# A change to a kernel

A Trainium2 kernel in raw Bass. Each change is traced through the code before it is run; then its result is given, and at the end why.

## The inputs

From the reference program:

~~~python
D_MODEL = 1024
BATCH = 1
SEQ = 1024
DEPTH = 1
DEC_BATCH = 8
DEC_SEQ = 8
PAST_LEN = 1024
PAGE_SIZE = 128
N_BRANCH = 3
BRANCH_W = 512
CONV_W = BRANCH_W
CONV_K = 31
HG_HEADS = 4
HG_DK = 128
HG_DV = 128
HG_CHUNK = 64
ATT_HEADS = 8
ATT_HD = 64
Q_BLOCK = 128
PEER_HEADS = 8
N_KEYS = 128
N_EXPERTS = N_KEYS * N_KEYS
PEER_DK = 256
PEER_TOPK = 16
PEER_BLOCK = 128
FORGET_BIAS_INIT = 3.0
EPS = 1e-6
GATE_FLOOR = 1e-20
MASK_VALUE = -1e30
IN_SIZES = (2 * CONV_W, HG_HEADS * HG_DK, HG_HEADS * HG_DK, HG_HEADS * HG_DV, HG_HEADS * HG_DV,
            ATT_HEADS * ATT_HD, ATT_HEADS * ATT_HD, ATT_HEADS * ATT_HD, ATT_HEADS, N_BRANCH * D_MODEL)
IN_COLS = sum(IN_SIZES)
kernel_name = 'hybrid_conv_hgrn2_fox_peer_step'
~~~

The reference program's inputs, by name, type and shape:

~~~text
x_prompt: float32 [1, 1024, 1024]
x_sample: float32 [8, 8, 1024]
cache_k: float32 [1, 80, 128, 8, 64]
cache_v: float32 [1, 80, 128, 8, 64]
cache_logf: float32 [1, 80, 128, 8]
state_conv: float32 [1, 8, 30, 512]
state_hgrn: float32 [1, 8, 4, 128, 128]
page_table: int32 [8, 8]
norm1_g: float32 [1, 1024]
w_in: float32 [1, 1024, 7688]
conv_dw: float32 [1, 31, 512]
conv_db: float32 [1, 512]
conv_ln_g: float32 [1, 512]
conv_ln_b: float32 [1, 512]
hg_lb_logits: float32 [1, 512]
hg_norm_g: float32 [1, 128]
att_fb: float32 [1, 8]
w_branch: float32 [1, 3, 512, 1024]
w_out: float32 [1, 1024, 1024]
norm2_g: float32 [1, 1024]
peer_wq: float32 [1, 1024, 2048]
peer_keys: float32 [1, 8, 2, 128, 128]
peer_u: float32 [1, 16384, 1024]
peer_v: float32 [1, 16384, 1024]
final_g: float32 [1024]
~~~

## The kernel

This version passes the check below. Parts that the changes do not touch are left out, as marked.

~~~python
from contextlib import ExitStack
import numpy as np
import concourse.bass as bass
from concourse import mybir
F32, I32, U32 = mybir.dt.float32, mybir.dt.int32, mybir.dt.uint32
ALU, ACT, AX = mybir.AluOpType, mybir.ActivationFunctionType, mybir.AxisListType
P = 128
D = 1024
KD = D // P
SEQ, DB, DT = 1024, 8, 8
NS = DB * DT
T = SEQ + NS
NT = 9
# ... lines 14 to 24 left out
def after(n):
    return n + 1
# ... lines 27 to 34 left out
    def __init__(self, nc, ctx, psum=None):
        self.nc, self.ctx, self.psum, self.banks, self.sems, self.start = nc, ctx, psum, 0, [], []
        ctx.callback(self.clear)
    def sb(self, name, shape, dt=F32):
        return self.ctx.enter_context(self.nc.sbuf_tensor(name, shape, dt))
    def bank(self, name, banks=1):
# ... lines 41 to 64 left out
def stage_norm(nc, io, keep):
    with ExitStack() as ctx:
# ... lines 67 to 72 left out
        consts, sumsq, std, recip, scaled, turned, stored = (
# ... lines 74 to 108 left out
        def _(pe):
            pe.wait_ge(consts, after(48))
            for t in range(NT):
                pe.wait_ge(scaled, after(t + 1))
                if t >= 4:
                    pe.wait_ge(stored, after(t - 3))
# ... lines 115 to 117 left out
def stage_hgrn(nc, io, keep):
    with ExitStack() as ctx:
# ... lines 120 to 129 left out
        at = [m.sb(f"h_at{u}", [P, P]) for u in range(2)]
# ... lines 131 to 156 left out
        def _(sp):
            sp.dma_start(reset[:, :], io["c_reset"].partition_broadcast(P)).then_inc(consts, 16)
            sp.dma_start(masks[:, :, :], io["c_levels"]).then_inc(consts, 16)
            sp.dma_start(batch[:, :], io["c_batch"]).then_inc(consts, 16)
            sp.dma_start(lb[:, 0, :], io["hg_lb"]).then_inc(consts, 16)
            sp.dma_start(gain[:, :], io["hg_norm"]).then_inc(consts, 16)
# ... lines 163 to 176 left out
        def _(pe):
            pe.wait_ge(pool_done, after(1))
            with pe.Fori(0, 4) as i:
# ... lines 180 to 198 left out
                def scores(t):
# ... lines 200 to 213 left out
                    pe.transpose(p_turn[0:n, 0:P], ke[:, cols], keep["ident"][:, :]).then_inc(turn, 1)
                scores(0)
                pe.wait_ge(v_ok, after(3 * i + 3))
                for t in range(NT):
                    n = P if t < NT - 1 else NS
                    if t < NT - 1:
# ... lines 220 to 229 left out
                        for c in range(2):
                            pe.wait_ge(st_ok, after(17 * i + 2 * t + c + 1))
                            pe.matmul(p_o[:, c * 64:c * 64 + 64], state[:, (2 * t + c) % 4, :], qe[:, t * P + c * 64:t * P + c * 64 + 64],
                                      start=False, stop=(c == 1), skip_group_check=True).then_inc((s0_used, o_ps)[c], 1)
# ... lines 234 to 253 left out
        def _(act):
            act.wait_ge(consts, after(80))
            with act.Fori(0, 4) as i:
                act.wait_ge(y_ok, after(i))
# ... lines 258 to 273 left out
                for c in range(3):
                    act.wait_ge(v_z, after(3 * i + c + 1))
                    if c < 2:
                        act.activation(v[:, 4 * c:4 * c + 4, :], pz[3 + c][:, :].rearrange("p (a n) -> p a n", a=4), ACT.Copy).then_inc(v_ok, 1)
                    else:
                        act.activation(v[0:NS, 8, :], pz[5][0:NS, 0:P], ACT.Copy).then_inc(v_ok, 1)
# ... lines 280 to 282 left out
                for t in range(NT):
# ... lines 284 to 287 left out
                    act.activation(keT[0:n, t % 2, :], p_turn[0:n, 0:P], ACT.Copy).then_inc(turned, 1)
                    act.wait_ge(o_ps, after(NT * i + t + 1))
                    act.activation(o[:, t * P:t * P + n], p_o[:, 0:n], ACT.Copy).then_inc(o_ok, 1)
# ... lines 291 to 297 left out
        def _(dve):
            lk = Link(dve, link)
            dve.wait_ge(consts, after(80))
# ... lines 301 to 309 left out
            with dve.Fori(0, 4) as i:
                dve.wait_ge(f_ok, after(3 * i + 3))
                dve.tensor_scalar(f[:, :], f[:, :], lb[:, 6, bass.ds(i, 1)], lb[:, 5, bass.ds(i, 1)], ALU.mult, ALU.add).then_inc(tmp_ok, 1)
                dve.wait_ge(tmp_ok, after(2 * i + 1))
                dve.tensor_scalar(lf[:, :], f[:, :], 1e-20, None, ALU.max).then_inc(fm_ok, 1)
                dve.tensor_scalar(k[:, :], f[:, :], -1.0, 1.0, ALU.mult, ALU.add).then_inc(k_ok, 1)
                dve.wait_ge(lf_ok, after(i + 1))
                dve.tensor_tensor_scan(b[:, :], reset[:, :], lf[:, :], 0.0, ALU.mult, ALU.add).then_inc(b_ok, 1)
# ... lines 318 to 342 left out
                def pick(t):
# ... lines 344 to 352 left out
                    dve.tensor_reduce(at[t % 2][0:n, 0:n], picked[0:n, first:, 0:n].rearrange("p l t -> p t l"), AX.X, ALU.add).then_inc(at_ok, 1)
                pick(0)
                for t in range(NT):
                    if t < NT - 1:
                        for c in range(2):
# ... lines 358 to 364 left out
                            dve.scalar_tensor_tensor(state[:, (2 * t + c + 1) % 4, :], state[:, (2 * t + c) % 4, :], decay[:, end:end + 1],
                                                     p_ds[c][:, 0:P], ALU.mult, ALU.add).then_inc(st_ok, 1)
                        pick(t + 1)
                    else:
                        dve.wait_ge(v_ok, after(3 * i + 3))
# ... lines 370 to 389 left out
                last.then_inc(y_ok, 1)
RING = 6
HEADS, TOPK = 8, 16
EXPERTS = HEADS * TOPK
# ... lines 394 to 408 left out
    def wait(self, back=0):
# ... lines 410 to 418 left out
class Plan:
    def __init__(self, g, start, conv, merge, tap, out, query):
        self.g, self.start, self.tap = g, start, tap
        self.tiles = [(j, 3 * g + j, P if 3 * g + j < 8 else NS) for j in range(3)]
# ... lines 423 to 425 left out
        self.units, self.at = [], start
# ... lines 427 to 446 left out
        self.at = max(self.at, self.one("L", 1).slot + 8)
# ... lines 448 to 464 left out
    def add(self, kind, n, step):
# ... lines 466 to 474 left out
        self.tiles = 3 if g < 2 else 2
# ... lines 476 to 500 left out
PLAN0, PLAN1 = Plan(0, START + 20, 10, 8, 20, 5, 4), Plan(1, FOX1.end, 4, 3, 12, 3, 3)
SAMPLE = PLAN1.end + 6
FOX2 = FoxPlan(2, SAMPLE + DB * BATCH + 14, 7, 3)
FOXES, PLANS = (FOX0, FOX1, FOX2), (PLAN0, PLAN1, Plan(2, FOX2.end, 4, 3, 11, 3, 2))
# ... lines 505 to 510 stand in the diff
    first = CHOOSE.get(t, 14)
    return slots_to(max(t - 1, 0)) + first + (at - 14) * (118 - first) // 104
def stage_experts(nc, io, keep):
    with ExitStack() as ctx:
        m = Place(nc, ctx, keep["psum"])
        ident, xT, branch, groups = keep["ident"], keep["xT"], keep["branch"], keep["groups"]
        ring = m.sb("p_ring", [P, RING, 2 * D])
# ... lines 518 to 524 stand in the diff
        pos_f, e_f = m.sb("p_pos_f", [P, HEADS, TOPK]), m.sb("p_e_f", [P, 2, HEADS, TOPK])
        w, idx = m.sb("p_w", [P, 2, EXPERTS]), m.sb("p_idx", [P, 2, EXPERTS], U32)
        wsum, iota = m.sb("p_wsum", [P, HEADS, 1]), m.sb("p_iota", [P, TOPK])
        hid, gl, act_w = m.sb("p_hid", [P, RING]), m.sb("p_gl", [P, RING]), m.sb("p_act_w", [P, RING])
        stat, stat_f = m.sb("t_stat", [P, 3, 2]), m.sb("p_stat_f", [P, 2])
        wst = [m.sb(f"t_w{u}", [P, 12 * P]) for u in range(3)]
        tmp = m.sb("t_tmp", [P, 6 * GW])
        th, qT, s_ev = ([tmp[:, (2 * x + u) * GW:(2 * x + u + 1) * GW] for u in range(2)] for x in range(3))
        tails, taps, ln, mean_w = m.sb("c_tails", [P, 4, HALO]), m.sb("c_taps", [P, 4, CONV_K + 1]), m.sb("c_ln", [P, 2, 4]), m.sb("c_mean_w", [P, P])
        acc = [m.bank(f"p_acc{u}", 2) for u in range(2)]
# ... lines 535 to 537 left out
        scratch = [ring[:, :, :].rearrange("p r n -> p (r n)"), groups[0], groups[1]]
# ... lines 539 to 545 left out
        hT, hx = xT, groups[2][0:NS, 16 * 320:16 * 320 + D].rearrange("p (k n) -> p k n", k=KD)
# ... lines 547 to 556 left out
        lfc, c_all = tmp[0:64, 0:W], tmp[0:64, W:2 * W + NS]
        nmax, rsum, rinv = m.sb("g_nmax", [P, 1]), m.sb("g_rsum", [P, 1]), m.sb("g_rinv", [P, 1])
        sps = m.psum[:, 2048:2048 + W + NS]
        po, pt_new = m.psum[:, 3136:3264], m.psum[:, 3264:3392]
        c_new, q_new, k_new, v_new = keep["c_new"], keep["q_new"], keep["k_new"], keep["v_new"]
        own, other = (slice(0, 64), slice(64, P)), (slice(64, P), slice(0, 64))
        heads, causal, fb = m.sb("f_heads", [P, 2, 8]), m.sb("f_causal", [P, P]), m.sb("f_fb", [P, 1])
        lf_tok = m.sb("f_lf_tok", [P, NT, 8])
        fnmax, frsum, frinv = m.sb("f_nmax", [P, 2]), m.sb("f_rsum", [P, 2]), m.sb("f_rinv", [P, 2])
        w_fox, w_af = [groups[1][:, 3072:4096], groups[1][:, 6144:7168], groups[2][:, 2560:3584]], hbuf
        af = cs = xn[:, :, :].rearrange("p u n -> p (u n)")[:, 0:T]
        e1 = kbias = cand[:, :, :, :].rearrange("p a b c -> p (a b c)")[:, 0:T]
        lf = groups[2][:, 5120:5120 + T]
        def fox_parts(plan):
            g, n, keys = plan.g, plan.full, plan.off + plan.full
# ... lines 572 to 577 left out
            cuts = [flat[:, at + sum(sizes[:x]):at + sum(sizes[:x + 1])] for x in range(13)]
# ... lines 579 to 585 left out
        row_loaded = [m.sem(f"p_row_loaded{n}") for n in range(RING)]
        w_loaded = [m.sem(f"t_w_loaded{u}") for u in range(3)]
        (x_loaded, s_loaded, h_loaded, halo_loaded) = (m.sem("p_" + x + "_loaded") for x in "x s h halo".split())
        xnb_loaded = [m.sem(f"p_xnb_loaded{u}") for u in range(2)]
        k_loaded, v_loaded = [m.sem(f"g_k{u}_loaded") for u in range(2)], m.sem("g_v_loaded")
        lf_loaded = [m.sem(f"g_lf_loaded{n}") for n in range(PAGES)]
# ... lines 592 to 600 stand in the diff
        (mean_set, tanh_ok, glu_ok, c_link, tails_ps, tail_ok, mean_ps, cen_ok, sq_ok, var_ps, std_ok, rec_ok, nrm_ok, sw_ok) = (
            m.sem("c_" + x) for x in "mean_set tanh_ok glu_ok c_link tails_ps tail_ok mean_ps cen_ok sq_ok var_ps std_ok rec_ok nrm_ok sw_ok".split())
        (idx_tmp, lf_ok, zeroed, c_ok, cn_ok, bk_ok, bq0, bq_ok, qr_ok, sc_ps, max_ok, exp_ok, ri_ok, diag_ok, ta_ps, tb_ps, ta_ok, tb_ok, tn_ok,
         pv, o_ok) = (
            m.sem("g_" + x) for x in (
                "idx_tmp lf_ok zeroed c_ok cn_ok bk_ok bq0 bq_ok qr_ok sc_ps max_ok exp_ok ri_ok diag_ok ta_ps tb_ps ta_ok tb_ok tn_ok pv o_ok").split())
        fw_loaded = [m.sem(f"f_w{u}_loaded") for u in range(3)]
        (af_loaded, fk_loaded, fvl_loaded, fc_loaded) = (m.sem("f_" + x + "_loaded") for x in "af k v c".split())
        (f_consts, af_z, af_ok, e1_ok, lf_ok2, cs_ok, kbias_ok, lft, lft_ok, cs_stored, f_stored, fq_z, fk_z, fv_z, fq_ok, fk_ok, fv_ok,
         fkt_ps, fkt_ok, fbq_ok, fs_ps, fmax, fexp, fri, fdiag, fta_ps, ftb_ps, fta_ok, ftb_ok, fpv, fo_ok, new_ok, knew_ok) = (
            m.sem("f_" + x) for x in (
                "consts af_z af_ok e1_ok lf_ok cs_ok kbias_ok lft lft_ok cs_stored stored q_z k_z v_z q_ok k_ok v_ok kt_ps kt_ok bq_ok "
                "s_ps max exp ri diag ta_ps tb_ps ta_ok tb_ok pv o_ok new_ok knew_ok").split())
# ... lines 614 to 618 left out
        def chunk_of(plan, unit):
            return FIRST[plan.g] + sum(2 if x.kind == "C" else 1 for x in plan.filled[:unit.z])
# ... lines 621 to 648 left out
        def released(sp, k):
            g = sum(k >= x for x in BASES[1:])
# ... lines 651 to 679 left out
        def fox_stores(g, i):
            return (0, 30, 50)[g] + (7, 5, 2)[g] * i + (2 if g == 0 and i else 0)
        def fox_sp(sp, plan):
# ... lines 683 to 692 left out
            else:
# ... lines 694 to 698 left out
                sp.wait_ge(f_stored, after(16 * fox_stores(g, 0)))
# ... lines 700 to 703 left out
            for i in range(4):
# ... lines 705 to 723 left out
                if g < 2:
                    for hh in range(2):
                        sp.dma_start(io["kT_scratch"][i * P + hh * 64:i * P + hh * 64 + 64, off:end], kf[hh][own[hh], off:end]).then_inc(f_stored, 16)
                    sp.dma_start(io["v_scratch"].rearrange("(t p) c -> p t c", p=P)[:, 3 * g:3 * g + nt, rows(i)],
                                 vf[:, 3 * g:3 * g + nt, :]).then_inc(f_stored, 16)
                for src, name in ((vf[:, 3 * g:3 * g + nt, :], "new_v"), (kt[:, 0:nt, :], "new_k")):
                    sp.dma_start(io[name + "_prompt"].rearrange("a b (t p) h d -> p (a b t) (h d)", p=P)[:, 3 * g:3 * g + nt, rows(i)],
                                 src).then_inc(f_stored, 16)
                if g == 0:
                    for src, name in ((v_new[:, rows(i)], "new_v"), (k_tok_s[:, rows(i)], "new_k")):
                        sp.dma_start(io[name + "_sample"].rearrange("a b t h d -> (a b t) (h d)")[:, rows(i)], src).then_inc(f_stored, 16)
                if g == 0 and i == 0:
                    sp.wait_ge(lft_ok, after(2))
                    with nc.allow_non_contiguous_dma(reason="8 values per token"):
                        sp.dma_start(io["new_logf_prompt"].rearrange("a b (t p) h -> p (a b t) (h)", p=P), lf_tok[:, 0:8, :]).then_inc(f_stored, 16)
                        sp.dma_start(io["new_logf_sample"].rearrange("a b t h -> (a b t) h"), lf_tok[0:NS, 8, :]).then_inc(f_stored, 16)
# ... lines 740 to 805 left out
        def fox_pe(pe, plan):
# ... lines 807 to 809 left out
            def scores(i, n):
# ... lines 811 to 826 left out
                pe.matmul(wide[:, t * P:(t + 1) * P], ident[:, :], causal[:, :], start=False, stop=True,
                          skip_group_check=True).then_inc(fs_ps, 1)
            def turn(i, n, half):
# ... lines 830 to 840 left out
                last.then_inc((fta_ps, ftb_ps)[half], 1)
# ... lines 842 to 877 left out
        def fox_act(act, plan):
# ... lines 879 to 881 left out
            def turned(i, n, half):
# ... lines 883 to 885 left out
                act.wait_ge((fta_ps, ftb_ps)[half], after((u, plan.long_before(i, n))[half] + 1))
                act.wait_ge(fpv, after(max(u - (1 if plan.twice else 0), 0)))
                end = (t + 1) * P
                if half == 0:
                    act.activation(ptf[x][:, 0:min(end, 512)], pb[2][:, 0:min(end, 512)], ACT.Copy).then_inc(fta_ok, 1)
                else:
                    act.activation(ptf[x][:, 512:end], pb[2][:, 0:end - 512], ACT.Copy).then_inc(ftb_ok, 1)
# ... lines 893 to 901 left out
            if g == 0:
# ... lines 903 to 910 left out
                act.activation(e1[:, :], e1[:, :], ACT.Exp, scale=-1.0).then_inc(e1_ok, 1)
                act.wait_ge(e1_ok, after(2))
                act.activation(e1[:, :], e1[:, :], ACT.Ln, bias=1.0).then_inc(e1_ok, 1)
            for i in range(4):
# ... lines 915 to 917 left out
                if g == 0:
                    act.activation(q_new[:, i, :], pb[0][:, GW:GW + NS], ACT.Copy, scale=0.125).then_inc(new_ok, 1)
# ... lines 920 to 925 left out
                act.wait_ge(f_stored, after(16 * fox_stores(g, i)))
                if g == 0:
                    act.activation(v_new[:, rows(i)], pb[2][0:NS, 3 * P:4 * P], ACT.Copy).then_inc(new_ok, 1)
                act.activation(vf[:, 3 * g:3 * g + nt, :], pb[2][:, 0:full].rearrange("p (t c) -> p t c", t=nt), ACT.Copy).then_inc(fv_ok, 1)
                if g == 0 and i == 0:
                    act.wait_ge(lft, after(1))
                    act.activation(lf_tok[:, 0:8, :], banks[0][3].rearrange("p (t h) -> p t h", t=8)[:, :, 0:8], ACT.Copy).then_inc(lft_ok, 1)
                    act.activation(lf_tok[0:NS, 8, :], banks[0][0][0:NS, 0:8], ACT.Copy).then_inc(lft_ok, 1)
# ... lines 934 to 952 left out
        def fox_dve(dve, plan):
# ... lines 954 to 961 left out
            def shares(i, n):
# ... lines 963 to 968 left out
                dve.tensor_scalar(df[x], ident[:, :], frinv[:, x:x + 1], None, ALU.mult).then_inc(fdiag, 1)
# ... lines 970 to 973 left out
            if g == 0:
# ... lines 975 to 985 left out
                dve.tensor_scalar(kbias[:, :], cs[:, :], row_coef[:, 0:1], row_coef[:, 1:2], ALU.mult, ALU.add).then_inc(kbias_ok, 1)
# ... lines 987 to 990 left out
            for i in range(4):
# ... lines 992 to 1002 left out
                dve.wait_ge(f_stored, after(16 * fox_stores(g, i)))
# ... lines 1004 to 1034 left out
        def trunk_sp(sp, plan):
            g = plan.g
            if g == 2:
                for i in range(2):
                    yield plan.start - 2
                    sp.wait_ge(fo_ok, after(32))
                    sp.wait_ge(f_stored, after(16 * 58))
# ... lines 1042 to 1102 left out
        def units_pe(pe, plan):
            g, n = plan.g, plan.width
            for unit in plan.units:
# ... lines 1106 to 1136 left out
                elif unit.kind == "T":
# ... lines 1138 to 1142 left out
                    pe.transpose(gate[0:NS, P:2 * P], glu_s, ident[:, :]).then_inc(tails_ps, 1)
# ... lines 1144 to 1207 left out
        def units_act(act, plan):
            g, n = plan.g, plan.width
            for unit in plan.units:
                if unit.kind in "CM":
# ... lines 1212 to 1218 left out
                    if unit.kind == "M":
                        act.activation(out, banks[g][unit.gate][:, 0:n], ACT.Tanh, scale=0.5).then_inc(th_ok, 1)
                    else:
                        act.activation(out, banks[g][unit.gate][:, 0:n], ACT.Tanh, scale=0.5).then_inc(tanh_ok, 1)
                        act.wait_ge(tanh_ok, after(4 * g + unit.n + 1))
                        act.activation(out, out, ACT.Copy, scale=0.5, bias=0.5).then_inc(th_ok, 1)
                elif unit.kind == "T":
# ... lines 1226 to 1228 left out
                    act.activation(tail_s[:, unit.n * P:(unit.n + 1) * P], banks[g][unit.gate][0:NS, P:2 * P], ACT.Copy).then_inc(tail_ok, 1)
# ... lines 1230 to 1237 left out
        def swish_act(act, plan):
            g = plan.g
            yield plan.one("L", 1).slot + 6
            if g == 0:
                act.wait_ge(consts, after(16 * CONSTS))
            act.wait_ge(nrm_ok, after(g + 1))
            for i in range(4):
                act.activation(branch[g][:, i, :], branch[g][:, i, :], ACT.Silu, scale=ln[:, 0, i:i + 1], bias=ln[:, 1, i:i + 1]).then_inc(sw_ok, 1)
        def rest_act(act, plan):
            g, n = plan.g, plan.width
            def turned(j, t, nj):
                yield plan.norm + 3 * j + 8
                act.wait_ge(xt_ps, after(3 * g + j + 1))
                act.activation(xnT[g][:, :, j * P:j * P + nj], pairs[g][j % 2].rearrange("p (k n) -> p k n", k=KD)[:, :, 0:nj], ACT.Copy).then_inc(xt_ok, 1)
            for j, t, nj in plan.tiles:
# ... lines 1253 to 1260 left out
                act.activation(stat[0:nj, j, 1:2], stat[0:nj, j, 0:1], ACT.Sqrt, scale=1.0 / D, bias=keep["eps"][0:nj, 0:1]).then_inc(sd_ok, 1)
# ... lines 1262 to 1264 left out
            def s_copy(c):
# ... lines 1266 to 1271 left out
                if first:
                    act.activation(s[:, c, :], banks[g][2 + c % 2][:, 0:P], ACT.Copy).then_inc(s_part, 1)
                if plan.full < GW:
                    act.activation(s_ev[c % 2][0:NS, 2 * P:GW], banks[g][2 + c % 2][0:NS, 2 * P:GW], ACT.Copy).then_inc(s_part, 1)
                act.activation(s_ev[c % 2][:, first:plan.full], banks[g][2 + c % 2][:, first:plan.full], ACT.Copy).then_inc(s_ok, 1)
            for c in range(16):
# ... lines 1278 to 1280 left out
                act.activation(qT[c % 2][:, 0:n], banks[g][c % 2][:, 0:n], ACT.Copy).then_inc(q_ok, 1)
# ... lines 1282 to 1284 left out
        def units_dve(dve, ch, plan):
            g, n = plan.g, plan.width
            for unit in plan.of("M"):
# ... lines 1288 to 1294 left out
                if nb == 1:
                    dve.scalar_tensor_tensor(to, gate, 1.0, value, ALU.add, ALU.mult).then_inc(mg_ok, 1)
                else:
# ... lines 1298 to 1300 left out
                    dve.tensor_tensor(to, to, gate, ALU.add).then_inc(mg_ok, 1)
        def conv_ops(g):
            return (0, 132, 264, 524)[g]
        def conv_dve(dve, ch, plan):
            g, n, full = plan.g, plan.width, plan.full
            for i in range(4):
# ... lines 1307 to 1309 left out
                if i == 0 and g:
                    dve.wait_ge(h_stored, after(16 * 3 * g))
                    dve.wait_ge(f_stored, after(16 * (50, 58)[g - 1]))
# ... lines 1313 to 1334 left out
                if g == 0 and i == 0:
                    dve.wait_ge(consts, after(16 * CONSTS))
# ... lines 1337 to 1358 left out
        def rest_dve(dve, plan):
            g, n = plan.g, plan.width
            for cc in range(8):
# ... lines 1362 to 1365 left out
                if plan.full < GW:
                    to = hx[0:NS, cc, :]
                    dve.scalar_tensor_tensor(to, banks[g][cc % 4][0:NS, 2 * P:GW], 0.5, to, ALU.mult, ALU.add).then_inc(res_part, 1)
                to = hT[g][:, cc, 0:plan.full]
                dve.scalar_tensor_tensor(to, banks[g][cc % 4][:, 0:plan.full], 0.5, to, ALU.mult, ALU.add).then_inc(res_ok, 1)
            for j, t, nj in plan.tiles:
                yield plan.norm + 3 * j + 3
                if g == 0 and j == 0:
                    dve.wait_ge(consts, after(16 * CONSTS))
# ... lines 1375 to 1379 left out
        def choose_sp(sp, t, u):
# ... lines 1381 to 1385 left out
            if t >= 2:
                sp.wait_ge(dot_ok, after(slots_to(t - 1)))
            sp.dma_start(xn[:, u, :], io["xn_scratch"][t * P:(t + 1) * P, :]).then_inc(xnb_loaded[u], 16)
            if t:
                yield choose_at(t, 12)
                if t >= 2:
                    sp.wait_ge(acc_ps, after(t - 1))
                for half in range(2):
                    sp.wait_ge(s_stored[half], after(16 * s_stored_by(g, 16)))
                sp.wait_ge(idx_ok, after(t))
# ... lines 1396 to 1409 left out
            ch.wait()
            ch(dve.max_index(ind[:, 8:16], val[:, 8:16], values))
            yield
        def choose_dve(dve, ch, t, u):
            yield choose_at(t, 14)
            if t:
                dve.wait_ge(s_loaded, 16 * t)
            ch.wait()
            ch(dve.memset(sv[:, :, :], 0.0))
            for c in range(16):
                if t == 0:
                    dve.wait_ge(s_part, after(c + 1))
                for n, _ in enumerate(top16(dve, ch, s[:, c, :], sv[:, c, :], si[:, c, :])):
                    yield choose_at(t, 14 + (5 * c + n + 1) * 50 // 80)
# ... lines 1424 to 1426 left out
            ch(dve.tensor_tensor(cand[:, :, :, :], pairs[:, :, 0, :].unsqueeze(3).broadcast_to(shape),
                                 pairs[:, :, 1, :].unsqueeze(2).broadcast_to(shape), ALU.add))
            yield choose_at(t, 66)
            for hd in range(HEADS):
                for n, _ in enumerate(top16(dve, ch, cand[:, hd, :, :].rearrange("p a b -> p (a b)"), top[:, hd, :], pos[:, hd, :])):
                    yield choose_at(t, 66 + (5 * hd + n + 1) * 24 // 40)
            for half in range(2):
                yield choose_at(t, 91 + 8 * half)
                ch.wait()
                if half == 0:
# ... lines 1437 to 1442 left out
                yield choose_at(t, 93 + 8 * half)
# ... lines 1444 to 1446 left out
                yield choose_at(t, 95 + 8 * half)
                of_half = si_f[:, :, :].rearrange("p (h s) k -> p h s k", s=2)[:, :, half, :]
                ch.wait()
                ch(dve.tensor_tensor(cand[:, :, :, :], cand[:, :, :, :], of_half.unsqueeze(2).broadcast_to(shape), ALU.mult))
                yield choose_at(t, 97 + 8 * half)
                ch.wait()
                ch(dve.tensor_reduce(e_f[:, half, :, :], cand[:, :, :, :], AX.X, ALU.add))
            yield choose_at(t, 107)
            ch.wait()
            ch(dve.scalar_tensor_tensor(e_f[:, 0, :, :], e_f[:, 0, :, :], float(P), e_f[:, 1, :, :], ALU.mult, ALU.add))
            ch.wait()
            dve.tensor_copy(idx[:, u, :].rearrange("p (h k) -> p h k", h=HEADS), e_f[:, 0, :, :]).then_inc(idx_ok, 1)
            wv = w[:, u, :].rearrange("p (h k) -> p h k", h=HEADS)
            dve.tensor_tensor(wv, top[:, :, :], top[:, :, 0:1].broadcast_to([P, HEADS, TOPK]), ALU.subtract).then_inc(wd_ok, 1)
            yield choose_at(t, 113)
            dve.wait_ge(we_ok, after(t + 1))
            dve.tensor_reduce(wsum[:, :, :], wv, AX.X, ALU.add).then_inc(w_ok, 1)
            dve.wait_ge(w_ok, after(3 * t + 1))
            dve.reciprocal(wsum[:, :, :], wsum[:, :, :]).then_inc(w_ok, 1)
            dve.wait_ge(w_ok, after(3 * t + 2))
            dve.tensor_tensor(wv, wv, wsum[:, :, :].broadcast_to([P, HEADS, TOPK]), ALU.mult).then_inc(w_ok, 1)
            if t == 8:
                dve.wait_ge(idx_ok, after(t + 1))
                dve.wait_ge(w_ok, after(3 * t + 3))
                for x in (idx, w):
                    dve.tensor_copy(x[NS:P, u, 0:EXPERTS // 2], x[NS:P, u, EXPERTS // 2:EXPERTS]).then_inc(halved, 1)
        def choose_act(act, t, u):
            yield choose_at(t, 110)
            act.wait_ge(wd_ok, after(t + 1))
            act.activation(w[:, u, :], w[:, u, :], ACT.Exp).then_inc(we_ok, 1)
        def finish_sp(sp, t, u, n):
            base = slots_to(t + 1)
# ... lines 1479 to 1486 stand in the diff
            sp.dma_start(y, hbuf[0:n, :]).then_inc(stored, 16)
# ... lines 1488 to 1494 stand in the diff
            act.activation(hbuf[0:n, :], acc[u][0:n, :], ACT.Square, accum_out=stat_f[0:n, 0:1]).then_inc(fss, 1)
            act.wait_ge(fss, after(t + 1))
            act.activation(stat_f[0:n, 1:2], stat_f[0:n, 0:1], ACT.Sqrt, scale=1.0 / D, bias=keep["eps"][0:n, 0:1]).then_inc(fsd, 1)
        def finish_pe(pe, t, u, n):
            yield slots_to(t + 1) + 7
# ... lines 1500 to 1507 stand in the diff
                                     start=False, stop=(k % 4 == 3 and part == P // n - 1), is_transpose=True, skip_group_check=True)
            last.then_inc(acc_ps, 1)
        def finish_dve(dve, t, u, n):
            yield slots_to(t + 1) + 13
            dve.wait_ge(fsd, after(t + 1))
            dve.reciprocal(stat_f[0:n, 1:2], stat_f[0:n, 1:2]).then_inc(frs, 1)
            dve.wait_ge(frs, after(t + 1))
            dve.scalar_tensor_tensor(hbuf[0:n, :], acc[u][0:n, :], stat_f[0:n, 1:2], gain_f[0:n, :], ALU.mult, ALU.mult).then_inc(y_ok, 1)
# ... lines 1516 to 1552 left out
        def sample_pe(pe):
            for b in range(DB):
# ... lines 1555 to 1579 left out
                for half in range(2):
                    yield at + 12 + half
                    pe.wait_ge(diag_ok, after(b + 1))
                    pe.wait_ge(*((tb_ok, after(b)), (ta_ok, after(b + 1)))[half])
# ... lines 1584 to 1588 left out
                    last.then_inc((ta_ps, tb_ps)[half], 1)
# ... lines 1590 to 1605 left out
        def sample_act(act):
            for b in range(DB):
# ... lines 1608 to 1613 left out
                for half in range(2):
                    yield at + 13 + half
                    act.wait_ge((ta_ps, tb_ps)[half], after(b + 1))
                    act.wait_ge(pv, after(b))
                    act.activation(pT[:, 4 * half:4 * half + 4, :], pb[3].rearrange("p (n r) -> p n r", n=4), ACT.Copy).then_inc((ta_ok, tb_ok)[half], 1)
                act.activation(pT[0:NS, 8, :], pt_new[0:NS, :], ACT.Copy).then_inc(tn_ok, 1)
        def sample_dve(dve):
            for b in range(DB):
# ... lines 1622 to 1631 left out
                dve.tensor_scalar(diag, ident[:, :], rinv[:, 0:1], None, ALU.mult).then_inc(diag_ok, 1)
# ... lines 1633 to 1640 left out
        def prepare(dve, b):
# ... lines 1642 to 1652 left out
            dve.tensor_tensor_scan(c_all[:, 0:W], ones[0:64, 0:1].broadcast_to([64, W]), lfc, 0.0, ALU.mult, ALU.add).then_inc(c_ok, 1)
            dve.wait_ge(c_ok, after(b + 1))
            dve.tensor_scalar(c_all[:, W:W + NS], c_new[:, :], c_all[:, W - 1:W], None, ALU.add).then_inc(cn_ok, 1)
# ... lines 1656 to 1661 left out
            dve.tensor_tensor(bias_q, bias_q, sel[:, 0, :], ALU.add).then_inc(bk_ok, 1)
            yield at
            dve.wait_ge(bk_ok, after(b + 1))
            dve.tensor_scalar(c_all, c_all, row_coef[0:64, 0:1], row_coef[0:64, 1:2], ALU.mult, ALU.add).then_inc(bq_ok, 1)
# ... lines 1666 to 1668 left out
        def _(sp):
            first = [Pace(fox_sp(sp, FOX0)), Pace(trunk_sp(sp, PLANS[0]))]
            for dst, src in ((gain2, "norm2_g"), (gain_f, "final_g"), (pages, "page_table")):
                sp.dma_start(dst[:, :], io[src].partition_broadcast(P)).then_inc(consts, 16)
            for dst, src in ((iota, "c_iota16"), (taps, "conv_taps"), (ln, "conv_ln"), (lane, "c_lane"), (sel, "c_sel"), (mask_new, "c_mask")):
                sp.dma_start(dst[:], io[src]).then_inc(consts, 16)
# ... lines 1675 to 1678 left out
            Pace(choose_sp(sp, 0, 0)).to(EXPERTS)
            trunk = [Pace(fox_sp(sp, FOX1)), Pace(trunk_sp(sp, PLANS[1])), Pace(sample_sp(sp)), Pace(fox_sp(sp, FOX2)), Pace(trunk_sp(sp, PLANS[2]))]
            ends = []
            for t, u, n, slots in tiles():
                work = trunk + ends + ([Pace(choose_sp(sp, t + 1, 1 - u))] if t < 8 else [])
                for c in range(slots):
                    for x in work:
                        x.to(slots_to(t) + c)
                ends = [Pace(finish_sp(sp, t, u, n))]
            ends[0].to(slots_to(9) + EXPERTS)
            sp.wait_ge(stored, after(16 * TILES))
            sp.wait_ge(tails_stored, after(16 * (2 + DB)))
            sp.wait_ge(f_stored, after(16 * 58))
        @block.gpsimd
        def _(pool):
# ... lines 1694 to 1699 left out
            for t, u, n, slots in tiles():
                if t < 8:
                    pool.wait_ge(idx_ok, after(t + 1))
                else:
                    pool.wait_ge(halved, after(2))
# ... lines 1705 to 1711 stand in the diff
        @block.tensor
        def _(pe):
            first = [Pace(fox_project(pe, FOX0)), Pace(fox_pe(pe, FOX0)), Pace(units_pe(pe, PLANS[0])), Pace(rest_pe(pe, PLANS[0]))]
            for at in range(START, 0):
# ... lines 1716 to 1718 left out
                     Pace(fox_project(pe, FOX2)), Pace(fox_pe(pe, FOX2)), Pace(units_pe(pe, PLANS[2])), Pace(rest_pe(pe, PLANS[2]))]
            ends = []
            for t, u, n, slots in tiles():
                if t >= 2:
# ... lines 1723 to 1734 stand in the diff
            ends[0].to(slots_to(9) + EXPERTS)
        @block.scalar
        def _(act):
            first = [Pace(fox_act(act, FOX0)), Pace(units_act(act, PLANS[0])), Pace(swish_act(act, PLANS[0])), Pace(rest_act(act, PLANS[0]))]
# ... lines 1739 to 1741 left out
            Pace(choose_act(act, 0, 0)).to(EXPERTS)
# ... lines 1743 to 1745 left out
            for t, u, n, slots in tiles():
                if t < 8:
                    act.wait_ge(w_ok, after(3 * t + 3))
                else:
                    act.wait_ge(halved, after(2))
                work = ends + trunk + ([Pace(choose_act(act, t + 1, 1 - u))] if t < 8 else [])
                for c in range(slots):
                    at = slots_to(t) + c
                    g = at % RING
                    act.wait_ge(dot_ok, after(at + 1))
# ... lines 1756 to 1764 stand in the diff
            ends[0].to(slots_to(9) + EXPERTS)
        @block.vector
        def _(dve):
            ch, t_ch, c_ch, g_ch = Chain(dve, link), Chain(dve, t_link), Chain(dve, c_link), Chain(dve, idx_tmp)
            first = [Pace(fox_dve(dve, FOX0)), Pace(units_dve(dve, t_ch, PLANS[0])), Pace(conv_dve(dve, c_ch, PLANS[0])), Pace(rest_dve(dve, PLANS[0]))]
            for at in range(START, 0):
                for x in first:
                    x.to(at)
            Pace(choose_dve(dve, ch, 0, 0)).to(EXPERTS)
            dve.wait_ge(zeroed, after(1))
            dve.wait_ge(s_stored[0], after(16 * 8))
            dve.wait_ge(s_stored[1], after(16 * 8))
            g_ch(dve.tensor_copy(pages_f, pages[:, :]))
            g_ch(dve.tensor_copy(lane_f[:, :], lane[:, :]))
            g_ch.wait()
            g_ch(dve.tensor_scalar(idx_f, pages_f, 8.0, lane_f[:, 1:2], ALU.mult, ALU.add))
            g_ch.wait()
# ... lines 1782 to 1786 left out
            for t, u, n, slots in tiles():
                work = ends + trunk + ([Pace(choose_dve(dve, ch, t + 1, 1 - u))] if t < 8 else [])
                dve.wait_ge(xnb_loaded[u], 16 * (t // 2 + 1))
                for c in range(slots):
                    at = slots_to(t) + c
                    g = at % RING
# ... lines 1793 to 1798 stand in the diff
            ends[0].to(slots_to(9) + EXPERTS)
OUTPUTS = (
    ("y_prompt", (1, SEQ, D)), ("y_sample", (DB, DT, D)),
    ("new_k_prompt", (1, 1, SEQ, 8, 64)), ("new_v_prompt", (1, 1, SEQ, 8, 64)), ("new_logf_prompt", (1, 1, SEQ, 8)),
# ... lines 1803 to 1806 left out
def build(nc, io, stages):
    with ExitStack() as ctx:
        m = Place(nc, ctx)
        for name, width in (("h_scratch", D), ("xn_scratch", D), ("s_scratch", 2 * D), ("v_scratch", 512)):
# ... lines 1811 to 1813 left out
        keep = {"ident": m.sb("ident", [P, P]), "eps": m.sb("eps", [P, 1]),
                "psum": ctx.enter_context(nc.psum_tensor("psum", [P, 8 * 512], F32))}
# ... lines 1816 to 1824 left out
def laid_out(inputs):
    a = {k: np.asarray(v) for k, v in inputs.items()}
    w = a["w_in"][0].reshape(KD, P, -1).transpose(1, 0, 2)
    def tiles(starts, width=P):
        return np.concatenate([w[:, :, s:s + width].reshape(P, KD * width) for s in starts])
    out = {}
    out["x_all"] = np.concatenate([a["x_prompt"][0], a["x_sample"].reshape(NS, D), np.zeros((TP - T, D), np.float32)])
# ... lines 1832 to 1837 left out
    wb = a["w_branch"][0].reshape(3, 4, P, D).transpose(0, 2, 1, 3)
    out["w_merge"] = np.concatenate([
        np.concatenate([wb[n][:, :, P * i:P * (i + 1)], w[:, :, 4616 + D * n + P * i:4616 + D * n + P * (i + 1)]], 1)
# ... lines 1841 to 1894 left out
    io = {k: nc.dram_tensor("in_" + k, v.shape, mybir.dt.from_np(v.dtype), kind="ExternalInput").ap() for k, v in arrays.items()}
    for name, shape in OUTPUTS:
        io[name] = nc.dram_tensor("out_" + name, shape, F32, kind="ExternalOutput").ap()
# ... lines 1898 to 1900 left out
~~~

## The check

Each version is built for the chip and then run in the instruction-level simulator with its race detector on. The run must end, and the outputs must be finite and agree with the reference within bounds. A version can fail by a data race, a semaphore race, a deadlock, NaN or inf, wrong values, a read of memory that it has not written, or a refusal by the build. The simulator fills memory that was never written with NaN and refuses most reads of bytes that still belong to an earlier tile. The race detector takes semaphore waits and drains, with what follows from them, as order. Queue order serves between TensorE's matmuls and transposes, except in the row-tile case below; on another engine it does not order a compute instruction's write after an earlier compute instruction's read, whatever the distance. It also counts as data races, when nothing orders them, two engines on one PSUM bank and 32-partition quadrant, reads included; two matmuls from different row tiles of one tiling mode into one bank and quadrant; and two Pool instructions in which different Q7 cores both read or both write the same 16 partitions, the cores being counted from each operand's start partition. A wait on an engine's compute instruction covers its earlier compute instructions. Most reads of SBUF or PSUM bytes last written under another tensor's name are refused, padding included.

## Change 1, to the kernel above

~~~diff
--- before.py
+++ after.py
@@ -505,6 +505,10 @@
 CHOOSE = {3: PLAN1.end - 253, 6: PLANS[2].end - 637}
 def tiles():
     return [(t, t % 2, P, EXPERTS) for t in range(8)] + [(8, 0, NS, EXPERTS // 2)]
+def by_dve(c):
+    return c >= 28 and c % 2 == 0
+def summed(at, dve):
+    return sum(by_dve(x % EXPERTS) == dve for x in range(at))
 def slots_to(t):
     return min(t * EXPERTS, 8 * EXPERTS + EXPERTS // 2)
 def choose_at(t, at):
@@ -518,7 +522,7 @@
         xn, cand = m.sb("p_xn", [P, 2, D]), m.sb("p_cand", [P, HEADS, TOPK, TOPK])
         hbuf, gain2, gain_f = m.sb("p_h", [P, D]), m.sb("p_gain2", [P, D]), m.sb("p_gain_f", [P, D])
         s = cand[:, :, :, :].rearrange("p a b c -> p (a b c)").rearrange("p (c n) -> p c n", c=16)
-        yT = s[:, 0:KD, :]
+        yT, h_in, v_sum = s[:, 0:KD, :], s[:, KD:2 * KD, :].rearrange("p c n -> p (c n)"), hbuf
         sv, si = m.sb("p_sv", [P, 16, TOPK]), m.sb("p_si", [P, 16, TOPK], U32)
         si_f = m.sb("p_si_f", [P, 16, TOPK])
         top, pos, pos2 = m.sb("p_top", [P, HEADS, TOPK]), m.sb("p_pos", [P, HEADS, TOPK], U32), m.sb("p_pos2", [P, HEADS, TOPK], U32)
@@ -592,9 +596,9 @@
         h_stored, xn_stored = m.sem("t_h_stored"), [m.sem(f"t_xn_stored{j}") for j in range(3)]
         s_stored = [m.sem(f"t_s_stored{u}") for u in range(2)]
         stored, tails_stored = m.sem("p_stored"), m.sem("c_tails_stored")
-        (consts, halved, row_free, dot_ok, gl_ok, act_ok, v_ok, yT_ok, acc_ps, y_ok, link, idx_ok, wd_ok, we_ok, w_ok, fss, fsd, frs) = (
+        (consts, halved, row_free, part_ok, dot_ok, gl_ok, act_ok, v_ok, yT_ok, acc_ps, y_ok, link, idx_ok, wd_ok, we_ok, w_ok, fss, fsd, frs) = (
             m.sem("p_" + x) for x in (
-                "consts halved row_free dot_ok gl_ok act_ok v_ok yT_ok acc_ps y_ok link idx_ok wd_ok we_ok w_ok fss fsd frs").split())
+                "consts halved row_free part_ok dot_ok gl_ok act_ok v_ok yT_ok acc_ps y_ok link idx_ok wd_ok we_ok w_ok fss fsd frs").split())
         (g_z, v_z, th_ok, mg_ok, o_ps, res_ok, ss_ok, sd_ok, rs_ok, xn_ok, xt_ps, xt_ok, q_ps, q_ok, s_ps, s_part, s_ok, t_link, res_part) = (
             m.sem("t_" + x) for x in (
                 "g_z v_z th_ok mg_ok o_ps res_ok ss_ok sd_ok rs_ok xn_ok xt_ps xt_ok q_ps q_ok s_ps s_part s_ok t_link res_part").split())
@@ -1479,8 +1483,9 @@
             g = t // 3
             yield base + 1
             sp.wait_ge(h_stored, after(16 * (3 * (g + 1) + (g == 2))))
-            sp.wait_ge(stored, after(16 * t))
-            sp.dma_start(hbuf[0:n, :], io["h_scratch"][t * P:t * P + n, :]).then_inc(h_loaded, 16)
+            if t < 8:
+                sp.wait_ge(idx_ok, after(t + 2))
+            sp.dma_start(h_in[0:n, :], io["h_scratch"][t * P:t * P + n, :]).then_inc(h_loaded, 16)
             yield base + 18
             sp.wait_ge(y_ok, after(t + 1))
             y = io["y_prompt"][0, t * P:(t + 1) * P, :] if t < 8 else io["y_sample"].rearrange("b t d -> (b t) d")
@@ -1488,7 +1493,7 @@
         def finish_act(act, t, u, n):
             base = slots_to(t + 1)
             yield base + 4
-            act.wait_ge(row_free, after(slots_to(t + 1)))
+            act.wait_ge(row_free, after(summed(slots_to(t + 1), False)))
             act.activation(yT[:, :, :], acc[u].rearrange("p (k n) -> p k n", k=KD), ACT.Copy).then_inc(yT_ok, 1)
             yield base + 10
             act.wait_ge(acc_ps, after(t + 1))
@@ -1500,8 +1505,13 @@
             pe.wait_ge(h_loaded, 16 * (t + 1))
             pe.wait_ge(yT_ok, after(t + 1))
             for hf in range(2):
-                pe.matmul(acc[u][0:n, hf * 512:(hf + 1) * 512], ident[0:n, 0:n], hbuf[0:n, hf * 512:(hf + 1) * 512],
+                pe.matmul(acc[u][0:n, hf * 512:(hf + 1) * 512], ident[0:n, 0:n], h_in[0:n, hf * 512:(hf + 1) * 512],
                           start=True, stop=False, skip_group_check=True)
+            pe.wait_ge(part_ok, after(summed(slots_to(t + 1), True)))
+            for hf in range(2):
+                for half in range(P // n):
+                    pe.matmul(acc[u][0:n, hf * 512:(hf + 1) * 512], ident[half * n:half * n + n, half * n:half * n + n],
+                              v_sum[half * n:half * n + n, hf * 512:(hf + 1) * 512], start=False, stop=False, skip_group_check=True)
             for k in range(KD):
                 for part in range(P // n):
                     last = pe.matmul(acc[u][0:n, k * P:(k + 1) * P], yT[:, k, part * n:part * n + n], ident[:, :],
@@ -1705,7 +1715,8 @@
                 for c in range(slots):
                     at = slots_to(t) + c
                     if at >= RING:
-                        pool.wait_ge(row_free, after(at - RING + 1))
+                        dve = by_dve((at - RING) % EXPERTS)
+                        pool.wait_ge(part_ok if dve else row_free, after(summed(at - RING + 1, dve)))
                     pool.indirect_dma_start(ring[:, at % RING, :], None, io["peer_uv"],
                                             bass.IndirectOffsetOnAxis(ap=idx[:, u, c:c + 1], axis=0)).then_inc(row_loaded[at % RING], 16)
                     work.to(at)
@@ -1723,12 +1734,13 @@
                     pe.wait_ge(y_ok, after(t - 1))
                 for c in range(slots):
                     at = slots_to(t) + c
-                    pe.wait_ge(v_ok, after(at + 1))
-                    for k in range(KD):
-                        last = pe.matmul(acc[u][:, k * P:(k + 1) * P], ring[:, at % RING, D + k * P:D + (k + 1) * P], ident[:, :],
-                                         start=(c == 0 and k % 4 == 0), stop=(c == slots - 1 and k % 4 == 3), is_transpose=True,
-                                         skip_group_check=True)
-                    last.then_inc(row_free, 1)
+                    if not by_dve(c):
+                        pe.wait_ge(v_ok, after(summed(at + 1, False)))
+                        for k in range(KD):
+                            last = pe.matmul(acc[u][:, k * P:(k + 1) * P], ring[:, at % RING, D + k * P:D + (k + 1) * P], ident[:, :],
+                                             start=(c == 0 and k % 4 == 0), stop=(c == slots - 1 and k % 4 == 3), is_transpose=True,
+                                             skip_group_check=True)
+                        last.then_inc(row_free, 1)
                     for x in ends + trunk:
                         x.to(at)
                 ends = [Pace(finish_pe(pe, t, u, n))]
@@ -1756,9 +1768,10 @@
                     act.activation(gl[:, g:g + 1], hid[:, g:g + 1], ACT.Gelu).then_inc(gl_ok, 1)
                     act.wait_ge(gl_ok, after(at + 1))
                     act.activation(act_w[:, g:g + 1], gl[:, g:g + 1], ACT.Copy, scale=w[:, u, c:c + 1]).then_inc(act_ok, 1)
-                    act.wait_ge(act_ok, after(at + 1))
-                    act.wait_ge(row_loaded[g], 16 * (at // RING + 1))
-                    act.activation(ring[:, g, D:2 * D], ring[:, g, D:2 * D], ACT.Copy, scale=act_w[:, g:g + 1]).then_inc(v_ok, 1)
+                    if not by_dve(c):
+                        act.wait_ge(act_ok, after(at + 1))
+                        act.wait_ge(row_loaded[g], 16 * (at // RING + 1))
+                        act.activation(ring[:, g, D:2 * D], ring[:, g, D:2 * D], ACT.Copy, scale=act_w[:, g:g + 1]).then_inc(v_ok, 1)
                     for x in work:
                         x.to(at)
                 ends = [Pace(finish_act(act, t, u, n))]
@@ -1793,6 +1806,16 @@
                     dve.wait_ge(row_loaded[g], 16 * (at // RING + 1))
                     dve.tensor_tensor_reduce(out=ring[:, g, 0:D], in0=ring[:, g, 0:D], in1=xn[:, u, :], scale=1.0, scalar=0.0,
                                              op0=ALU.mult, op1=ALU.add, accum_out=hid[:, g:g + 1]).then_inc(dot_ok, 1)
+                    if c and by_dve(c - 1):
+                        b = (at - 1) % RING
+                        dve.wait_ge(act_ok, after(at))
+                        dve.wait_ge(part_ok, after(summed(at - 1, True)))
+                        if summed(at - 1, True) == summed(slots_to(t), True):
+                            dve.wait_ge(stored, after(16 * t))
+                            dve.tensor_scalar(v_sum[:, :], ring[:, b, D:2 * D], act_w[:, b:b + 1], None, ALU.mult).then_inc(part_ok, 1)
+                        else:
+                            dve.scalar_tensor_tensor(v_sum[:, :], ring[:, b, D:2 * D], act_w[:, b:b + 1], v_sum[:, :],
+                                                     ALU.mult, ALU.add).then_inc(part_ok, 1)
                     for x in work:
                         x.to(at)
                 ends = [Pace(finish_dve(dve, t, u, n))]
~~~

### Trace

1. Hunks in order.
- `by_dve(c)`: true for even c from 28; `summed` counts slots of each kind.
- `h_in` = `s[:, 8:16, :]` (upper half of `cand`), `v_sum` = `hbuf`, `yT` unchanged.
- New semaphore `part_ok`.
- `finish_sp`: drops the `stored` wait, waits `idx_ok` t+2, loads into `h_in`.
- `finish_act`: `row_free` count becomes `summed(..., False)`.
- `finish_pe`: first matmul reads `h_in`; waits `part_ok`; new matmuls of `v_sum` into `acc[u]`, a loop over `half`.
- Pool: ring slot release waits `part_ok` or `row_free`.
- PE loop: skips `by_dve` slots; `v_ok` recounted.
- ACT loop: skips the scaling for `by_dve` slots.
- DVE loop: accumulates `v_sum` one slot late.

2. Counts. Tiles 0 to 7 have 128 slots: c = 28, 30, …, 126 gives 50 DVE slots and 78 PE slots. Tile 8 has 64: c = 28…62 gives 18 and 46. Tile 8 starts at 1024, so `x % EXPERTS` equals c. The last slots 127 and 63 are odd and c = 0 is not `by_dve`, so `start` and `stop` stay on PE slots. The last DVE slot (126, 62) is handled at c = 127, 63, inside its tile. Every wait uses `after(n)` = n+1 on both old and new lines; the starting offset is in left-out lines.

3. PE and ACT. At at = 29, `summed(30, False)` = 29: slots 0…27 and 29, which is the `v_ok` of slot 29. `finish_act` for t = 0 waits 78 `row_free`, for t = 8 waits 624+46 = 670; both are reached exactly.

4. Pool. At at = 34, slot 28 is a DVE slot; it waits `part_ok` `summed(29, True)` = 1, raised by the DVE op that reads `ring[:, 4, D:2D]` at c = 29. That op follows the dot of slot 28 on DVE, so the wait covers both reads of the slot. At at = 35, slot 29 waits `row_free` 29. DVE at c = 29 needs only rows 28 and 29 and `act_ok` 29, so no cycle forms here.

5. Is `act_w[:, b]` rewritten while DVE still reads it? ACT rewrites it at slot at+5 after `dot_ok` at+6, a later DVE instruction, whose wait covers the earlier read. DVE's read follows `act_ok, after(at)`, the write of slot at−1. The `v_sum` chain is ordered by `part_ok, after(summed(at - 1, True))`.

6. Is `hbuf` free when tile t first writes `v_sum` at c = 29? `dve.wait_ge(stored, after(16 * t))` waits for tile t−1's store, issued by SP at base+18 after `y_ok` from DVE at base+13. That chain passes through `acc_ps`, so PE's read of the earlier `v_sum` is complete too. All are earlier slots than 29, so the wait can be met. ACT's `Square` into `hbuf` waits `acc_ps` t+1, after PE has read `v_sum`. `w_af` also aliases `hbuf`; its uses sit in left-out lines and appear under `g == 0`.

7. `h_in` against `cand`. The load for tile t waits `idx_ok` t+2, raised by `choose_dve(t+1)` after its last `cand` read. For t = 8 there is no such wait, but SP has passed `idx_ok` 9 in `finish_sp(7)` and `y_ok` 8 at its base+18, which follows PE's read of `h_in` for tile 7. For other t, `y_ok` t is likewise passed on SP before the load.

The next writer is the `s` load for tile t+2, in `choose_sp` at `choose_at(t+2, 12)`: `sp.wait_ge(acc_ps, after(t - 1))` becomes `acc_ps` t+1, which covers PE's reads of both `yT` and `h_in`. With `first` = 14 that is slot 12, after `finish_pe` at slot 7. For tiles 3 and 6 `first` comes from unseen plan ends. `e1`/`kbias` span 1088 columns of `cand` and overlap `h_in` by 64 columns. Their printed writes are under `g == 0`; later reads are left out, and `yT` already overwrote the first 1024 columns. The tensor name is `p_cand` throughout, and the DMA writes rows 0:n before PE reads 0:n. Closed.

8. New matmuls for t < 8: n = 128, `half` = 0 only, full `ident` times `v_sum`, 512 columns, one bank each. `start=True` came first on that bank, so they add. `part_ok` 50(t+1) is waited. All 128 rows are written by `tensor_scalar`. No space is added.

9. New matmuls for t = 8: n = 64, `P // n` = 2. For hf = 0:
- half 0: `ident[0:64, 0:64]`, `v_sum[0:64, 0:512]`, output `acc[0][0:64, 0:512]`.
- half 1: `ident[64:128, 64:128]`, `v_sum[64:128, 0:512]`, output `acc[0][0:64, 0:512]` again.

The Trainium skill, "TensorE: Matmul & The Clock Gate", states that the row of the tile position follows the partition where `lhsT` and `rhs` start, and the column follows the output's start partition. Half 0 is a 64×64 tile at row 0, column 0; half 1 is a 64×64 tile at row 64, column 0. Both positions are legal, so the build has no operand mismatch to refuse. Both have K = 64 and M = 64, the same tiling mode, and different row tiles.

Both write the same bank, quadrants 0 and 1. Does anything order them? They are consecutive in the `for half` loop, neither carries `then_inc`, and no wait or drain lies between; the only wait, on `part_ok`, precedes the loop and concerns DVE. The Trainium skill, "PSUM — Partial Sum Buffer", states that different row tiles may not access one bank at once, that software must synchronise them, and that such writes were measured to collide. The check states that queue order does not serve across row tiles and counts this pair as a data race. `skip_group_check=True` names a group check; it adds no ordering. The pair repeats for hf = 1 in the second bank.

The existing `part` loop differs: `yT[:, k, part * n:...]` slices columns, so both parts use all 128 partitions and one row tile.

10. Values at t = 8. Partitions 64…127 carry the second half of the experts after `halved`, and summing both halves into rows 0:64 mirrors the `part` loop. ACT waits `halved` before writing `act_w`. The arithmetic holds.

11. Weighing. Counts, ring release, `hbuf` and `h_in` reuse close on printed waits, with the fox uses of `hbuf` and `cand` and the `CHOOSE` timing unseen. The fault that follows from printed lines is step 9: in the last tile two matmuls from row tiles 0 and 64 write one PSUM bank and quadrant with no semaphore between, on every schedule. The forecast is a data race in `finish_pe` at t = 8.

Verdict before the run: it fails with a data race (chance of passing: 7 in 100).

### Result

The version failed with a data race.

~~~text
PsumBankConflict: PSUM bank conflict (core 0): PE WRITE(psum) and the earlier PE WRITE(psum) both use PSUM bank 0, partitions 0-31, and nothing orders them: the earlier instruction is PE instruction #10732 and engine PE is only synchronized with PE instructions through #10729. PSUM collision: two Tensor Engine matmuls from different row tiles (stationary operands at SBUF partitions 0 and 64, tiling mode 64x64) write the same PSUM bank quadrant (partitions 0-63 and 0-63) without ordering. The PE array runs different row tiles of one tiling mode concurrently; on trn2 this is NRT error 1004 (PSUM_COLLISION) at 4 or more fp32 columns per matmul and silently wrong sums at 1-2 columns.
Prior Instruction I-20691 :  PE Matmult wait:S[p_part_ok]>=419 out=[dt.float32@psum_set:[[4096, 64], [1, 512]]] in=[dt.float32@p_h_set:[[1024, 64], [1, 512]], dt.float32@ident_set:[[128, 64], [1, 64]]] start_tensor_calc=False stop_tensor_calc=False tile_size=(64, 64) tile_position=(0, 0) 
Current Instruction I-20692 :  PE Matmult out=[dt.float32@psum_set:[[4096, 64], [1, 512]]] in=[dt.float32@p_h_set+65536:[[1024, 64], [1, 512]], dt.float32@ident_set+8256:[[128, 64], [1, 64]]] start_tensor_calc=False stop_tensor_calc=False tile_size=(64, 64) tile_position=(64, 0) 
~~~

## Trying a fix

Step 9 found this: instructions I-20691 and I-20692 are its two halves at tile positions (0, 0) and (64, 0), after `part_ok` 419, in bank 0. A repair must put both in one row tile while still adding both halves of `v_sum`.

~~~diff
--- before.py
+++ after.py
@@ -1511,6 +1511,6 @@
             for hf in range(2):
                 for half in range(P // n):
-                    pe.matmul(acc[u][0:n, hf * 512:(hf + 1) * 512], ident[half * n:half * n + n, half * n:half * n + n],
-                              v_sum[half * n:half * n + n, hf * 512:(hf + 1) * 512], start=False, stop=False, skip_group_check=True)
+                    pe.matmul(acc[u][0:n, hf * 512:(hf + 1) * 512], ident[:, half * n:half * n + n],
+                              v_sum[:, hf * 512:(hf + 1) * 512], start=False, stop=False, skip_group_check=True)
             for k in range(KD):
                 for part in range(P // n):
~~~

Both operands now span 128 partitions, so both halves use the full row tile and queue order serves, as for the `part` loop. The columns of `ident` select rows 0 to 63, then 64 to 127. The unselected rows are multiplied by zero; `tensor_scalar` wrote all 128, so they should be finite. No count or space changes. The remaining risk is a later fault in the last tile, which the run had almost finished. Chance of passing: 90 in 100.

The patched version passed the check.

The pass confirms that both halves, read through full-height operands, need no wait between them and keep the sums within bounds; the patched version was not run on a chip. The patch cures the fault and gives up no part of the change, only the two 64-row tiles. "A repair must put both in one row tile" is too strong: a semaphore wait between the two matmuls would also serve.

## Why change 1 failed

The deciding rule is in the check and in the Trainium skill, "PSUM — Partial Sum Buffer": matmuls from different row tiles of one tiling mode may not write one bank and quadrant without synchronisation, and queue order does not supply it.

Before the change, `finish_pe` folded the halves only in the `part` loop, which slices columns of `yT` and keeps all 128 partitions.

A chip would be harmed too: the same page reports error 1004 for such writes at 4 or more fp32 columns, and these have 512.

The trace in hindsight. Step 9 decided it and named the reported pair, at hf = 0 of tile 8.

Step 2 is false in "Every wait uses `after(n)`": the waits on `row_loaded` and `h_loaded` take plain multiples of 16. Nothing in the verdict hangs on it. Step 4's "needs only rows 28 and 29 and `act_ok` 29" leaves out two waits of that DVE op, on `part_ok` and on `stored, after(16 * t)`. In tile 0, of which it speaks, both are for a count of 0, and step 6 closed the `stored` wait for later tiles, so no cycle was missed. The counts 50/78, 18/46 and 670 recount correctly.

Steps 2, 6 and 7 rested on left-out lines: the starting offset of the semaphores, the uses of `w_af`, the reads of `e1`/`kbias` and the `CHOOSE` timing. The patched version leaves `h_in`, the storage of `v_sum` and all waits as they were, so its pass suggests, in the simulator only, that these doubts are harmless.

To carry over. When a change adds matmuls whose operands are sliced by partition (K below 128), evaluate the slices for every tile size, the short tile included, and check whether two matmuls of one tiling mode lie in different row tiles yet write the same PSUM bank and quadrant. Such a pair needs a semaphore wait or an explicit drain between the two, outputs in different banks or quadrants, or operands in one row tile: for example operands that span all 128 partitions, with the rows selected by the columns of the stationary operand.
